# A change to a kernel

A Trainium2 kernel in Tile. Each change is traced through the code before it is run; then its result is given, and at the end why.

## The inputs

From the reference program:

~~~python
D_MODEL = 2048
BATCH = 1
SEQ = 512
DEPTH = 1
DEC_BATCH = 8
DEC_SEQ = 8
PAST_LEN = 2048
PAGE_SIZE = 128
ATT_HEADS = 8
ATT_HEAD_DIM = 128
ATT_WIDTH = ATT_HEADS * ATT_HEAD_DIM
DILATED_PATTERNS = ((128, 1), (512, 4), (2048, 16))
ATT_WINDOW_MAX = 2048
ATT_BLOCK = 128
ATT_SCALE = ATT_HEAD_DIM ** -0.5
N_REL_BUCKETS = 32
REL_MAX_DIST = 2048
SSM_WIDTH = 512
SSM_GROUP = 16
SSM_GROUPS = SSM_WIDTH // SSM_GROUP
SSM_STATE = 64
SGU_WIDTH = 512
SGU_HEADS = 4
SGU_HEAD_DIM = SGU_WIDTH // SGU_HEADS
SGU_CHUNK = 128
MIX_WIDTH = ATT_WIDTH + SSM_WIDTH + SGU_WIDTH
IN_COLS = 3 * ATT_WIDTH + SSM_WIDTH + 2 * SGU_WIDTH
FFN_HIDDEN = -((-8 * D_MODEL) // (3 * 256)) * 256
EPS = 1e-6
NEG_INF = -1e30
kernel_name = 'hybrid_dilated_s5_gmlp_decoder_step'
_first_inputs = setup_inputs
_narrow_inputs = setup_inputs
~~~

The reference program's inputs, by name, type and shape:

~~~text
x_prompt: float32 [1, 512, 2048]
x_sample: float32 [8, 8, 2048]
cache_attn_k: float32 [1, 8, 2048, 8, 128]
cache_attn_v: float32 [1, 8, 2048, 8, 128]
state_ssm_re: float32 [1, 8, 32, 64]
state_ssm_im: float32 [1, 8, 32, 64]
rel_bias: float32 [32, 8]
w_in: float32 [1, 2048, 4608]
w_out: float32 [1, 2048, 2048]
g_pre_mix: float32 [1, 2048]
g_post_mix: float32 [1, 2048]
g_mix_out: float32 [1, 2048]
ssm_lam_re: float32 [1, 32, 64]
ssm_lam_im: float32 [1, 32, 64]
ssm_log_step: float32 [1, 32]
ssm_b_re: float32 [1, 32, 64, 16]
ssm_b_im: float32 [1, 32, 64, 16]
ssm_c_re: float32 [1, 32, 16, 64]
ssm_c_im: float32 [1, 32, 16, 64]
ssm_d: float32 [1, 512]
ssm_w_glu: float32 [1, 512, 512]
ssm_b_glu: float32 [1, 512]
sgu_g: float32 [1, 512]
sgu_w: float32 [1, 4, 128, 128]
sgu_b: float32 [1, 4, 128]
g_pre_ffn: float32 [1, 2048]
g_post_ffn: float32 [1, 2048]
w_gate: float32 [1, 2048, 5632]
w_up: float32 [1, 2048, 5632]
w_down: float32 [1, 5632, 2048]
~~~

## The kernel

This version passes the check below. Parts that the changes do not touch are left out, as marked.

~~~python
import math
from contextlib import ExitStack
import numpy as np
import concourse.bass as bass
import concourse.tile as tile
from concourse import mybir
F32 = mybir.dt.float32
F32R = mybir.dt.float32r
I32 = mybir.dt.int32
AF = mybir.ActivationFunctionType
ALU = mybir.AluOpType
AX = mybir.AxisListType
PSUM = bass.MemoryType.PSUM
DRAM = bass.MemoryType.DRAM
P = 128
T = 576
HT = 288
NP_ = 512
EPS = 1e-6
ATT_SCALE = 128 ** -0.5
NEG = -1e30
FLOW = 3.0e38
NHID = 44
# ... lines 24 to 33 stand in the diff
    @property
    def t(self):
        return self.clk["PE"]
    def span(self, ap):
        name, dims = ap.tensor.name, list(ap.ap)
        lo = ap.offset
        if bass.MemoryType.DRAM not in str(ap.space):
            lo = lo % dims[0][0] if len(dims) > 1 and dims[0][0] > 0 else lo
            dims = dims[1:]
        return name, lo, lo + sum((n - 1) * abs(st) for st, n in dims) + 1
    def ready(self, ap, eng=None):
        name, lo, hi = self.span(ap)
        r = 0.0
        for a, b, e, w in self.writes.get(name, ()):
# ... lines 48 to 61 stand in the diff
            l.append((lo, hi, end, eng))
            self.writes[name] = l[-48:]
        if self.hold:
            self.end = max(self.end, end)
        return end
    def add(self, gen):
        s = [gen, self.t, False]
        self.streams.append(s)
        return s
    def _advance(self, s):
        self.end = 0.0
# ... lines 73 to 78 left out
        s[1] = self.end + 250.0
    def _pass(self):
        moved = False
        for s in list(self.streams):
            if s[2] or s[1] > self.t:
                continue
            if self.clk["DVE"] > self.t + 3000 or self.clk["ACT"] > self.t + 3000:
                continue
            c = sum(self.clk.values())
            self._advance(s)
            moved = moved or s[2] or sum(self.clk.values()) != c
# ... lines 90 to 94 left out
    def until(self, cond):
        n = 0
        while not cond():
            if not self._pass():
                n += 1
                assert n < 200000
                self.clk["PE"] += 100.0
    def drain(self, s=None):
        self.until((lambda: not self.streams) if s is None else (lambda: s[2]))
class Eng:
    def __init__(self, drv, eng, kind):
        self.drv, self.eng, self.kind = drv, eng, kind
    def __getattr__(self, fn):
        f = getattr(self.eng, fn)
        drv, kind = self.drv, self.kind
        def call(*args, **kw):
            r = f(*args, **kw)
            aps = [a for a in list(args) + list(kw.values()) if isinstance(a, bass.AP)]
            outs = [kw[k] for k in ("out", "accum_out") if isinstance(kw.get(k), bass.AP)]
            if "out" not in kw:
                outs.append(args[0])
            ins = [a for a in aps if not any(a is o for o in outs)]
            o = outs[0] if "out" in kw else args[0]
            n = max(1, math.prod(o.shape[1:]))
            if fn == "dma_start":
                b = o.shape[0] * n * 4.0
                run = list(o.ap)[-1][1] * 4.0 if list(o.ap)[-1][0] == 1 else 4.0
                drv.op("DMA", max(450.0, b / 360.0 * max(1.0, 512.0 / run)), outs, ins, 1600.0)
            elif kind == "PE":
                if fn == "transpose":
                    d = 30 + 0.62 * o.shape[0]
                elif kw["rhs"].dtype == F32R:
                    d = max(105, 0.4275 * n)
                elif o.shape[0] == 32:
# ... lines 129 to 131 left out
                drv.op("PE", d, outs, ins)
            elif kind == "DVE":
                if fn in ("tensor_copy", "tensor_scalar", "memset") and not any(bass.MemoryType.PSUM in str(a.space) for a in aps):
                    d = 68 + 0.53 * n
                elif fn == "scalar_tensor_tensor":
                    d = 62 + 1.16 * n
                elif fn == "tensor_tensor_reduce":
                    d = 130 + 1.07 * n
                elif fn == "tensor_reduce":
                    d = 70 + 1.07 * max(math.prod(a.shape[1:]) for a in ins)
                else:
                    d = 62 + 1.06 * n
                drv.op("DVE", d, outs, ins)
            elif kind == "ACT":
                drv.op("ACT", 170 + 0.84 * n + (90 if "accum_out" in kw else 0), outs, ins)
            else:
                drv.op("POOL", 100 + n, outs, ins)
            return r
        return call
class Slots:
    def __init__(self, tiles):
        self.free = list(tiles)
    def take(self):
        while not self.free:
            yield
        return self.free.pop(0)
    def take2(self):
        while len(self.free) < 2:
            yield
        return self.free.pop(0), self.free.pop(0)
    def give(self, *tiles):
        self.free.extend(tiles)
def build(tc, io, debug=None):
    nc = tc.nc
    es = ExitStack()
    es.enter_context(tc.manual_schedule())
    D = Driver()
    V, S, G, E, Q = (Eng(D, e, k) for e, k in ((nc.vector, "DVE"), (nc.scalar, "ACT"), (nc.gpsimd, "POOL"),
# ... lines 170 to 176 stand in the diff
    ap_ = es.enter_context(tc.tile_pool(name="ap", bufs=1, space=PSUM))
    stok = Slots([sp.tile([P, 512], F32, name="s%d" % i, tag="s%d" % i) for i in range(3)])
    accs = Slots([ap_.tile([P, 512], F32, name="acc")])
    def mm_tile():
        return mmp.tile([P, 2, 512], F32, name="mm", tag="mm")
    ident = cst.tile([P, P], F32, name="ident")
    ones = cst.tile([P, 1], F32, name="ones")
    gains = cst.tile([P, 5, 16], F32, name="gains")
    RS = cst.tile([P, T], F32, name="RS")
    sqacc = cst.tile([P, T], F32, name="sqacc")
    bglu = cst.tile([P, 4], F32, name="bglu")
    G_PRE, G_MIX, G_POST, G_FPRE, G_FPOST = range(5)
    mixd = dr.tile([16, P, T], F32, name="mixd")
    mbd = dr.tile([4, P, T], F32, name="mbd")
# ... lines 191 to 197 stand in the diff
    pieces = []
    for i in range(8):
        if i == 0:
            pieces.append(("A", io["wa"][0][:, :512]))
            pieces.append(("A", io["wa"][0][:, 512:]))
        else:
            pieces.append(("A", io["wa"][i]))
    for i in range(8):
        pieces.append(("B", io["wb"][i]))
    def tile_pieces(name, ap, *idx):
        pieces.append((name + (0,), ap[idx + (0,)]))
        pieces.append((name + (1,), ap[idx + (1,)]))
# ... lines 210 to 215 left out
    for m in range(16):
        pieces.append((("o1", m), io["wo"][m, 0]))
    for m in range(16):
        pieces.append((("o2", m), io["wo"][m, 1]))
    hid0 = 0
    for c, n in enumerate(CHUNKS):
        for i in range(n):
            hdn = hid0 + i
            if hdn == 0:
                for half in range(2):
                    for gu in range(2):
                        pieces.append((("gu", 0, gu, half), io["wgu"][0, gu, half]))
            else:
                for gu in range(2):
                    tile_pieces(("gu", hdn, gu), io["wgu"], hdn, gu)
        k0 = (n + 1) // 2
        for m in range(16):
            pieces.append((("dn", c, m, 0), io["wd%d" % c][m][:, :k0 * P]))
# ... lines 234 to 240 stand in the diff
        n = a.shape[1]
        r = wp.tile([P, n], F32, name="wr", tag="wr", bufs=2)
        Q.dma_start(r, a)
        PI["raw"].append((r, n))
    def split_next():
        r, n = PI["raw"][len(PI["split"])]
        hi = wp.tile([P, n], F32R, name="wh", tag="wh")
        lo = wp.tile([P, n], F32R, name="wl", tag="wl")
        S.activation(hi, r, AF.Copy)
        V.tensor_tensor(lo, r, hi.bitcast(F32), op=ALU.subtract)
        PI["split"].append((hi, lo))
    def pump(i):
        n = len(pieces)
        while len(PI["split"]) < min(i + SPLIT_AHEAD + 1, n):
# ... lines 255 to 257 left out
            while len(PI["raw"]) < min(len(PI["split"]) + 2, n):
# ... lines 259 to 266 left out
    def mm3(out, wh, wl, xh, xl, first, last):
        for n, (w, x) in enumerate(((wh, xh), (wh, xl), (wl, xh))):
            for b in range(2):
                E.matmul(out[b], lhsT=w, rhs=x[:, b * HT:(b + 1) * HT], start=first and n == 0,
                         stop=last and n == 2)
# ... lines 272 to 277 left out
    small = es.enter_context(tc.tile_pool(name="small", bufs=2))
    def rsqrt_small(v, n, bufs=2):
        y = small.tile([P, n], I32, name="rq_y", tag="rq_y%d" % n, bufs=bufs)
        hv = small.tile([P, n], F32, name="rq_h", tag="rq_h%d" % n, bufs=bufs)
        t = small.tile([P, n], F32, name="rq_t", tag="rq_t%d" % n, bufs=bufs)
        V.tensor_scalar(y, v.bitcast(I32), 1, None, op0=ALU.logical_shift_right)
# ... lines 284 to 293 left out
    def rs_chain(sq, dim, out, rs_keep=None):
        p, q = yield from stok.take2()
        for i in range(5):
            E.matmul(p[:, i:i + 1], lhsT=sq[:, tok(i)], rhs=ones, start=True, stop=True)
        yield
        v = small.tile([P, 5], F32, name="rv", tag="rv")
        V.tensor_scalar(v, p[:, :5], 1.0 / dim, EPS, op0=ALU.mult, op1=ALU.add)
        r = rsqrt_small(v, 5)
        if rs_keep is not None:
            V.tensor_copy(rs_keep, r)
        yield
        for i in range(4):
            E.matmul(q[:, i * P:(i + 1) * P], lhsT=r[:, i:i + 1].to_broadcast([P, P]), rhs=ident,
                     start=True, stop=True)
        E.matmul(p[:, 64:128], lhsT=r[:, 4:5].to_broadcast([P, P]), rhs=ident[:, 64:128],
                 start=True, stop=True)
        yield
        S.activation(out[:, :NP_], q, AF.Copy)
        S.activation(out[:, NP_:], p[:, 64:128], AF.Copy)
        stok.give(p, q)
        yield
    RSt = cst.tile([P, 5], F32, name="RSt")
    zsp = tc.tile_pool(name="zsp", bufs=1)
    zs_ = zsp.__enter__()
    early = tc.tile_pool(name="early", bufs=1, side="right")
    ep = early.__enter__()
    stp = tc.tile_pool(name="stp", bufs=2, side="right")
# ... lines 321 to 325 left out
    def split_x(k):
        g = gains[:, G_PRE, k:k + 1]
        S.activation(XH[:, k], xr[k], AF.Copy, scale=g)
        V.scalar_tensor_tensor(XL[:, k], xr[k], g, XH[:, k].bitcast(F32), op0=ALU.mult, op1=ALU.subtract)
        if k == 0:
            S.activation(sqacc, xr[k], AF.Square)
        else:
            q = st.tile([P, T], F32, name="xq", tag="xq", bufs=2)
            S.activation(q, xr[k], AF.Square)
# ... lines 335 to 343 left out
    G.memset(ones, 1.0)
# ... lines 345 to 351 left out
    class Later:
        def __init__(self, eng, ops):
            self.eng, self.ops = eng, ops
        def __getattr__(self, fn):
            return lambda *a, **k: self.ops.append(lambda: getattr(self.eng, fn)(*a, **k))
# ... lines 357 to 503 left out
    def setup_B(q):
        pr = prm[q]
# ... lines 506 to 514 left out
        V.tensor_tensor(ta, br, e1, op=ALU.mult)
        yield
        V.tensor_tensor(ba, bi, e2, op=ALU.mult)
        next_prm(q + 2)
        yield
        V.tensor_tensor(ba, ba, ta, op=ALU.add)
# ... lines 521 to 535 left out
    def setup_C(q):
        while len(y_done) < q - 1:
            yield
        pr = prm[4 + q]
# ... lines 540 to 552 left out
        V.tensor_tensor(ca, ca, ta, op=ALU.add)
# ... lines 554 to 596 left out
        while q not in BT or D.ready(BT[q][0]) > D.t:
# ... lines 598 to 661 left out
        while q not in h_done or q not in DT or D.ready(DT[q][0]) > D.t:
# ... lines 663 to 690 left out
    def glu():
# ... lines 692 to 702 left out
        for m in range(4):
# ... lines 704 to 716 left out
            sv = sg.rearrange("p (j k) -> p j k", j=8)
# ... lines 718 to 741 left out
        V.tensor_tensor(WS, WS, t1, op=ALU.add)
        swap(t2, h0)
        V.tensor_tensor(t2, t2, g["G8I"][:, :, 0:1].to_broadcast(sh), op=ALU.mult)
        V.tensor_tensor(WS, WS, t2, op=ALU.add)
# ... lines 746 to 750 left out
    stok.free = []
# ... lines 752 to 797 left out
    def chain_all():
        ub = D.add(u_bounce())
        yield from rs_chain(sqacc, 2048, RS, RSt)
        t = yield from utok.take()
        tv = t.rearrange("p (k j) -> p k j", j=8)
        V.tensor_tensor(tv[:, 8:72], RS[:, :NP_].rearrange("p (k j) -> p k j", j=8),
                        mk8[:, None, :].to_broadcast([P, 64, 8]), op=ALU.mult)
        V.tensor_tensor(tv[:, 0:8], RS[:, NP_:].rearrange("p (k j) -> p k j", j=8),
                        mk8[:, None, :].to_broadcast([P, 8, 8]), op=ALU.mult)
        V.tensor_reduce(RSu, tv, axis=AX.X, op=ALU.add)
        utok.give(t)
        while not ub[2]:
            yield
        for q in range(4):
            yield from stage_W(q)
            if q % 2:
                while "G8I" not in g:
# ... lines 815 to 822 left out
    sgp = tc.tile_pool(name="sgp", bufs=1, side="right")
    gp = sgp.__enter__()
    gB = gp.tile([P, 512], F32, name="gB")
    Q.dma_start(gB, io["sgu_g"].to_broadcast([P, 512]))
    wT = gp.tile([P, 4, P], F32, name="wT")
    Q.dma_start(wT, io["sgu_wT"])
    tru = utok.free.pop(0)
# ... lines 830 to 835 left out
    Q.dma_start(bsg, io["sgu_b"].to_broadcast([P, 4, P]))
    pa, pb = mm_tile(), mm_tile()
    pvs = [pa[:, 0], pa[:, 1], pb[:, 0], pb[:, 1], ax]
    for k in range(16):
# ... lines 840 to 843 left out
        if k == 4:
            V.tensor_tensor(wT, wT, tri[:, None, :].to_broadcast([P, 4, P]), op=ALU.mult)
            V.tensor_tensor(w8, w8, tri8[:, None, :].to_broadcast([P, 4, 64]), op=ALU.mult)
            utok.give(tru)
        for i in range(5):
            for n, (x, w) in enumerate(((XH, hi), (XL, hi), (XH, lo))):
                E.matmul(pvs[i], lhsT=x[:, k, tok(i)], rhs=w[:, k % 2], start=(k == 0 and n == 0),
                         stop=(k == 15 and n == 2))
            D.work()
    if debug: print("CLK B end", {k: int(v) for k, v in D.clk.items()})
    gv = []
    ln = [small.tile([P, 5], F32, name="ln%d" % i, tag="ln%d" % i) for i in range(3)]
    for i in range(5):
        gv.append(gp.tile([P, 512], F32, name="gv%d" % i))
    for i in range(2):
        V.tensor_scalar(gv[i], pvs[i], RSt[:, i:i + 1], None, op0=ALU.mult)
    for i in (2, 3, 4, 0, 1):
        src, sc = (gv[i], 1.0) if i < 2 else (pvs[i], RSt[:, i:i + 1])
        S.activation(gv[i], src, AF.Gelu_apprx_tanh, scale=sc, accum_out=ln[0][:, i:i + 1])
    accs.give(ax)
    def sgu_v():
        V.tensor_scalar(ln[0], ln[0], -1.0 / 512, None, op0=ALU.mult)
        yield
        sq = yield from utok.take()
        for i in range(5):
            S.activation(sq[:, :512], gv[i], AF.Square, bias=ln[0][:, i:i + 1], accum_out=ln[1][:, i:i + 1])
# ... lines 870 to 874 left out
        for i in (4, 0, 1, 2, 3):
            V.tensor_scalar(gv[i], gv[i], ln[0][:, i:i + 1], r[:, i:i + 1], op0=ALU.add, op1=ALU.mult)
            V.tensor_tensor(gv[i], gv[i], gB, op=ALU.mult)
            mix_s.append(D.add(sgu_mix(i)))
            yield
    def sgu_mix(i):
        yield
        while D.ready(gv[i]) > D.t:
# ... lines 883 to 885 left out
        p = yield from stok.take()
        m0 = yield from utok.take()
        mb = m0[:, :512].rearrange("p (h t) -> p h t", h=4)
        for h in range(4):
            if i < 4:
                E.matmul(p[:, h * P:(h + 1) * P], lhsT=gv[i][:, h * P:(h + 1) * P], rhs=wT[:, h], start=True, stop=True)
            else:
                E.matmul(p[:, h * 64:(h + 1) * 64], lhsT=gv[i][:, h * P:(h + 1) * P], rhs=w8[:, h], start=True, stop=True)
# ... lines 894 to 896 left out
        else:
            mv = mb.rearrange("p h t -> p (h t)")[:, :256]
            V.tensor_tensor(mv.rearrange("p (h n t) -> p h n t", h=4, n=8),
                            p[:, :256].rearrange("p (h n t) -> p h n t", h=4, n=8),
                            bsg[:, :, None, 0:8].to_broadcast([P, 4, 8, 8]), op=ALU.add)
        stok.give(p)
        yield
        if i < 4:
            Q.dma_start(mbd[:, :, i * P:(i + 1) * P].rearrange("h p t -> p h t"), mb)
        else:
            Q.dma_start(mbd[:, :, NP_:].rearrange("h p t -> p h t"), mv.rearrange("p (h t) -> p h t", h=4))
        utok.give(m0)
# ... lines 909 to 930 stand in the diff
        h2 = halves(ps)
        k = 0
        tot = sum(n for _, n in names)
        for nm, n in names:
            hi, lo = piece(nm)
            for kk in range(n):
                mm3(h2, hi[:, kk], lo[:, kk], XH[:, xk0 + k], XL[:, xk0 + k], k == 0, k == tot - 1)
                k += 1
# ... lines 939 to 941 left out
    def sgu_out(h, ps):
        gu = gp.tile([P, T], F32, name="gu", tag="gu", bufs=2)
        V.tensor_tensor(v2(gu), pv(ps), v2(RS), op=ALU.mult)
# ... lines 945 to 947 left out
        V.tensor_tensor(gu, gu, mb, op=ALU.mult)
        G.dma_start(mixd[4 + h], gu)
        add_sq(sgu_sq, gu, h == 0, gp.tile([P, T], F32, name="gq", tag="gq"))
    def dma_when(out, src):
        while D.ready(src) > D.t:
            yield
        Q.dma_start(out, src)
# ... lines 955 to 963 left out
    heads = [(h, w) for h in range(8) for w in range(3)]
    for h, w in heads[:3]:
# ... lines 966 to 970 left out
    gup = tc.tile_pool(name="gup", bufs=1, side="right")
# ... lines 972 to 979 left out
    while not ssm_s[2] and nh < 24:
        head_tile(*heads[nh])
        nh += 1
    if debug: print("heads before attention", nh, {k: int(v) for k, v in D.clk.items()})
    D.drain()
    if debug == "early":
        Q.dma_start(io["o_y"][0:4].rearrange("a p t -> p a t"), yd.rearrange("(a p) j k -> p a (j k)", a=4))
        Q.dma_start(io["dbg"][0:8], mixd[0:8])
        early.__exit__(None, None, None)
        zsp.__exit__(None, None, None)
        es.close()
        return
    early.__exit__(None, None, None)
    ppm = tc.tile_pool(name="ppm", bufs=1)
    pp = ppm.__enter__()
    spm = tc.tile_pool(name="spm", bufs=1, side="right")
    sq_ = spm.__enter__()
    att_sq = sq_.tile([P, T], F32, name="att_sq")
    QP = [sq_.tile([P, 2, 2, 4, 32], F32, name="QP%d" % i) for i in range(2)]
    KN = [sq_.tile([P, 2, 64], F32, name="KN%d" % i) for i in range(2)]
# ... lines 1000 to 1164 stand in the diff
            S.activation(sw, sw, AF.Exp, bias=mx[:, 5:6], accum_out=mx[:, 6:7])
            yield
            V.reciprocal(mx[:, 7:8], mx[:, 6:7])
            V.tensor_scalar(mx[:, 8:12], sel, mx[:, 7:8], None, op0=ALU.mult)
            pt = sq_.tile([P, 11, P], F32, name="Ps", tag="Ps")
            for b in range(3):
                p = yield from stok.take()
                for i in range(4 * b, min(4 * b + 4, 11)):
                    w = P if i < 10 else 64
                    E.transpose(p[:w, (i % 4) * P:(i % 4 + 1) * P], sw[:, i * P:i * P + w], ident)
                yield
                if b < 2:
                    S.activation(pt[:, 4 * b:4 * b + 4], p.rearrange("p (i r) -> p i r", i=4), AF.Copy)
                else:
                    S.activation(pt[:, 8:10], p[:, :256].rearrange("p (i r) -> p i r", i=2), AF.Copy)
                    S.activation(pt[:64, 10], p[:64, 256:384], AF.Copy)
                stok.give(p)
# ... lines 1182 to 1248 stand in the diff
        for w in range(3):
            src = (qd, io["o_k"], io["o_v"])[w][2 * pr:2 * pr + 2, :, NP_:]
            while D.ready(src) > D.t:
                yield
            Q.dma_start(t[:, w], src.rearrange("h p t -> p h t"))
        yield
        i = pr % 2
        for hh in range(2):
            for n4 in range(2):
                S.activation(QP[i][:, hh, n4, :, n4 * 16 + hh * 8:n4 * 16 + hh * 8 + 8],
# ... lines 1259 to 1265 stand in the diff
        yield
        S.activation(VN[i], p[:64, :256].rearrange("p (h e) -> p h e", h=2), AF.Copy)
# ... lines 1268 to 1278 stand in the diff
        spm.__exit__(None, None, None)
        ppm.__exit__(None, None, None)
        zsp.__exit__(None, None, None)
        es.close()
        return
    ppm.__exit__(None, None, None)
    zsp.__exit__(None, None, None)
    zp = tc.tile_pool(name="zp", bufs=1)
    zpool = zp.__enter__()
    Z2 = zpool.tile([P, 16, T], F32, name="Z2")
    mp = tc.tile_pool(name="mp", bufs=1)
    mpool = mp.__enter__()
    def mix_tile(k, rs):
        m = mpool.tile([P, T], F32, name="mx", tag="mx", bufs=3)
        Q.dma_start(m, mixd[k])
        if rs is not None:
            V.tensor_tensor(m, m, rs, op=ALU.mult)
        g = gains[:, G_MIX, k:k + 1]
        S.activation(XH[:, k], m, AF.Copy, scale=g)
# ... lines 1298 to 1301 left out
    for m in range(16):
        ps = main_tile([(("o1", m), 8)])
        S.activation(v2(Z2[:, m]), pv(ps), AF.Copy)
    D.drain()
    RSa = att_sq
    r_s = D.add(rs_chain(att_sq, 1024, RSa))
# ... lines 1308 to 1319 left out
    trp = tc.tile_pool(name="trp", bufs=1, side="right")
# ... lines 1321 to 1323 left out
    for k in range(16):
# ... lines 1325 to 1329 left out
        G.dma_start(x2d[k], x2)
        g = gains[:, G_FPRE, k:k + 1]
        S.activation(XH[:, k], x2, AF.Copy, scale=g)
# ... lines 1333 to 1343 left out
    ffm = tc.tile_pool(name="ffm", bufs=1, side="right")
# ... lines 1345 to 1349 left out
    for c, n in enumerate(CHUNKS):
        for i in range(n):
# ... lines 1352 to 1364 left out
            S.activation(AH[:, i], u1, AF.Copy)
# ... lines 1366 to 1394 left out
    es.close()
def _bucket(dist):
    dist = np.asarray(dist)
    df = np.maximum(dist, 1).astype(np.float32)
    large = 16 + (np.log(df / np.float32(16)) / np.float32(math.log(2048 / 16)) * np.float32(16)).astype(np.int32)
    return np.where(dist < 16, dist, np.minimum(large, 31))
def _count(d):
    return ((d >= 0) & (d <= 128)).astype(int) + ((d >= 0) & (d % 4 == 0) & (d <= 512)) + \
        ((d >= 0) & (d % 16 == 0) & (d <= 2048))
def _consts():
    f = np.float32
    c = {"ident": np.eye(P, dtype=f)}
    s = np.arange(P)
    c["tri"] = (s[:, None] <= s[None, :]).astype(f)
    r, q = np.arange(P) - 64, np.arange(64)
    c["tri8"] = ((r[:, None] >= 0) & (r[:, None] // 8 == q[None] // 8) & (r[:, None] % 8 <= q[None] % 8)).astype(f)
# ... lines 1411 to 1434 stand in the diff
def _lay(inp):
    f = np.float32
    a = {k: np.asarray(v) for k, v in inp.items()}
    o = dict(_consts())
    x = np.concatenate([a["x_prompt"].reshape(512, 2048), a["x_sample"].reshape(64, 2048)], 0)
    o["xT"] = x.T.reshape(16, P, T).transpose(1, 0, 2)
    w = a["w_in"][0]
    o["wa"] = w[:, 3072:3584].reshape(8, 2, P, 512).transpose(0, 2, 1, 3).reshape(8, P, 1024)
    o["wb"] = w[:, 4096:4608].reshape(8, 2, P, 512).transpose(0, 2, 1, 3).reshape(8, P, 1024)
    def tiles(w, nh=2):
        k, m = w.shape
        return w.reshape(nh, k // P // nh, P, m // P, P).transpose(3, 0, 2, 1, 4).reshape(m // P, nh, P, k // nh)
    o["wi"] = tiles(np.concatenate([w[:, :3072], w[:, 3584:4096]], 1))
    wo = a["w_out"][0]
    o["wo"] = tiles(np.concatenate([wo[1024:], wo[:1024]], 0))
    o["wgu"] = np.stack([tiles(a["w_gate"][0]), tiles(a["w_up"][0])], 1)
    wd = a["w_down"][0].reshape(NHID, P, 16, P)
    h0 = 0
    for c, n in enumerate(CHUNKS):
        o["wd%d" % c] = wd[h0:h0 + n].transpose(2, 1, 0, 3).reshape(16, P, n * P)
        h0 += n
    gm = a["g_mix_out"][0]
    o["gains"] = np.stack([v.reshape(16, P).T for v in (a["g_pre_mix"][0], np.concatenate([gm[1024:], gm[:1024]]),
                                                        a["g_post_mix"][0], a["g_pre_ffn"][0], a["g_post_ffn"][0])], 1)
    o["bglu"] = a["ssm_b_glu"][0].reshape(4, P).T
    o["wglu"] = a["ssm_w_glu"][0].reshape(4, P, 512).transpose(1, 0, 2)
    def dup(v):
        return np.concatenate([v, v], 0)
# ... lines 1463 to 1466 left out
    o["ssmb"] = np.stack([dup(b).reshape(P, 4, 8, 16) for b in bs], 0).reshape(2, 2, P, 4, 8, 16) \
        .transpose(0, 3, 2, 1, 4, 5)
    o["dsk"] = a["ssm_d"][0].reshape(32, 16).T
    o["h0"] = np.concatenate([a[k][0].transpose(2, 1, 0) for k in ("state_ssm_re", "state_ssm_im")], 0)
    o["sgu_g"] = a["sgu_g"]
    sw = a["sgu_w"][0]
    o["sgu_wT"] = sw.transpose(2, 0, 1)
    w8 = np.zeros((P, 4, 64), f)
    for n in range(8):
        w8[64 + n * 8:72 + n * 8, :, n * 8:n * 8 + 8] = sw[:, :8, :8].transpose(2, 0, 1)
    o["sgu_w8"] = w8
    o["sgu_b"] = a["sgu_b"]
    rel = a["rel_bias"]
# ... lines 1480 to 1492 stand in the diff
    k0 = 0
    for c, n in enumerate(KW):
        o["kt%d" % c] = ck[..., k0:k0 + n].reshape(4, 2, 2, P, 4 * n)
        k0 += n
    cv = a["cache_attn_v"][0][:, keep].reshape(2, 4, 10, P, 4, 2, P)
    o["vc"] = cv.transpose(4, 2, 3, 1, 0, 5, 6).reshape(4, 10, P, 2048)
    return {k: np.ascontiguousarray(v) for k, v in o.items()}
_OUTS = {"o_y": (16, P, T), "o_k": (8, P, T), "o_v": (8, P, T), "o_ssm_p": (P, 32), "o_ssm_s": (P, 32, 8),
         "o_sgu_v": (64, 512)}
def kernel(**inputs):
# ... lines 1503 to 1506 left out
    arrays, io = {}, {}
    for name, a in _lay(inputs).items():
        arrays[f"in_{name}_dram"] = a
        io[name] = nc.dram_tensor(f"in_{name}_dram", a.shape, mybir.dt.from_np(a.dtype), kind="ExternalInput").ap()
    for name, shape in _OUTS.items():
        io[name] = nc.dram_tensor(f"{name}_dram", shape, F32, kind="ExternalOutput").ap()
# ... lines 1513 to 1516 left out
    c = np.ascontiguousarray
    y = g["o_y"].reshape(2048, T).T
    k, v = (g[n].transpose(2, 0, 1) for n in ("o_k", "o_v"))
    sp, ss = g["o_ssm_p"], g["o_ssm_s"]
    return (c(y[:512]).reshape(1, 512, 2048), c(y[512:]).reshape(8, 8, 2048),
            c(k[:512]).reshape(1, 1, 512, 8, P), c(v[:512]).reshape(1, 1, 512, 8, P),
            c(sp[:64].T).reshape(1, 1, 32, 64), c(sp[64:].T).reshape(1, 1, 32, 64),
            c(k[512:]).reshape(1, 8, 8, 8, P), c(v[512:]).reshape(1, 8, 8, 8, P),
            c(ss[:64].transpose(2, 1, 0)).reshape(1, 8, 32, 64), c(ss[64:].transpose(2, 1, 0)).reshape(1, 8, 32, 64),
            c(g["o_sgu_v"]).reshape(1, 8, 8, 512))
~~~

## The check

Each version is built for the chip and then run in the instruction-level simulator with its race detector on. The run must end, and the outputs must be finite and agree with the reference within bounds. A version can fail by a data race, a semaphore race, a deadlock, NaN or inf, wrong values, a read of memory that it has not written, or a refusal by the build. The simulator fills memory that was never written with NaN and refuses most reads of bytes that still belong to an earlier tile. Tile gives a tile its slot at its first write; tiles of one tag take their slots in the order in which the code first writes them, while other ready work may be reordered; a deadlock over slots is found when the kernel is built.

## Change 1, to the kernel above

~~~diff
--- before.py
+++ after.py
@@ -24,10 +24,13 @@
 CHUNKS = [9, 9, 9, 9, 8]
 MAGIC = 12582912.0
 KW = [512, 256, 512]
+TBW = 648
+NKV = 6
 class Driver:
     def __init__(self):
         self.clk = {"PE": 0.0, "DVE": 0.0, "ACT": 0.0, "POOL": 0.0, "DMA": 0.0}
         self.writes = {}
+        self.reads = {}
         self.streams = []
         self.end = 0.0
         self.hold = True
@@ -48,14 +51,23 @@
             if a < hi and lo < b:
                 r = max(r, e + (130.0 if w == eng else 220.0))
         return r
+    def free(self, ap):
+        return self.reads.get(ap.tensor.name, 0.0)
     def op(self, eng, dur, outs, ins, fixed=0.0):
         start = self.clk[eng]
         for a in ins:
             start = max(start, self.ready(a, eng))
+        if eng == "DMA":
+            for a in outs:
+                if bass.MemoryType.DRAM not in str(a.space):
+                    start = max(start, self.free(a))
         end = start + dur
         self.clk[eng] = end
         if eng == "DMA":
             end += fixed
+        for a in ins:
+            n = a.tensor.name
+            self.reads[n] = max(self.reads.get(n, 0.0), end + 100.0)
         for o in outs:
             name, lo, hi = self.span(o)
             l = [x for x in self.writes.get(name, ()) if not (lo <= x[0] and x[1] <= hi)]
@@ -170,7 +182,7 @@
                                                (nc.tensor, "PE"), (nc.sync, "SP")))
     cst = es.enter_context(tc.tile_pool(name="cst", bufs=1))
     xp = es.enter_context(tc.tile_pool(name="xp", bufs=1))
-    wp = es.enter_context(tc.tile_pool(name="wp", bufs=3))
+    wp = es.enter_context(tc.tile_pool(name="wp", bufs=2))
     dr = es.enter_context(tc.tile_pool(name="dr", bufs=1, space=DRAM))
     mmp = es.enter_context(tc.tile_pool(name="mmp", bufs=2, space=PSUM))
     sp = es.enter_context(tc.tile_pool(name="sp", bufs=1, space=PSUM))
@@ -191,7 +203,7 @@
     x2d = dr.tile([16, P, T], F32, name="x2d")
     ud = dr.tile([512, 8, 72], F32, name="ud")
     yd = dr.tile([512, 8, 72], F32, name="yd")
-    tbd = dr.tile([8, P, 640], F32, name="tbd")
+    tbd = dr.tile([8, P, TBW], F32, name="tbd")
     qd = dr.tile([8, P, T], F32, name="qd")
     XH = xp.tile([P, 16, T], F32R, name="XH")
     XL = xp.tile([P, 16, T], F32R, name="XL")
@@ -234,7 +246,7 @@
             pieces.append((("dn", c, m, 1), io["wd%d" % c][m][:, k0 * P:]))
         hid0 += n
     PI = {"raw": [], "split": []}
-    SPLIT_AHEAD = 2
+    SPLIT_AHEAD = 1
     cur = [0]
     def raw_load():
         a = pieces[len(PI["raw"])][1]
@@ -909,22 +921,22 @@
     mix_s = []
     sgu_s = D.add(sgu_v())
     def bias_tables(pool):
-        ohp = pool.tile([32, 640], F32, name="ohp")
+        ohp = pool.tile([32, TBW], F32, name="ohp")
         rel = pool.tile([32, 8], F32, name="rel")
-        lnp = pool.tile([8, 640], F32, name="lnp")
+        lnp = pool.tile([8, TBW], F32, name="lnp")
         Q.dma_start(ohp, io["ohp"])
         Q.dma_start(rel, io["rel"])
-        Q.dma_start(lnp, io["lncp"].to_broadcast([8, 640]))
+        Q.dma_start(lnp, io["lncp"].to_broadcast([8, TBW]))
         yield
         p, q = yield from stok.take2()
         E.matmul(p[:8], lhsT=rel, rhs=ohp[:, :512], start=True, stop=True)
-        E.matmul(q[:8, :P], lhsT=rel, rhs=ohp[:, 512:], start=True, stop=True)
+        E.matmul(q[:8, :TBW - 512], lhsT=rel, rhs=ohp[:, 512:], start=True, stop=True)
         yield
         V.tensor_tensor(lnp[:, :512], p[:8], lnp[:, :512], op=ALU.add)
-        V.tensor_tensor(lnp[:, 512:], q[:8, :P], lnp[:, 512:], op=ALU.add)
+        V.tensor_tensor(lnp[:, 512:], q[:8, :TBW - 512], lnp[:, 512:], op=ALU.add)
         stok.give(p, q)
         yield
-        Q.dma_start(tbd, lnp[:, None, :].to_broadcast([8, P, 640]))
+        Q.dma_start(tbd, lnp[:, None, :].to_broadcast([8, P, TBW]))
         yield
     def main_tile(names, xk0=0):
         ps = mm_tile()
@@ -1000,165 +1012,148 @@
     VN = [sq_.tile([64, 2, P], F32, name="VN%d" % i) for i in range(2)]
     for q in QP:
         G.memset(q, 0.0)
-    ohb = sq_.tile([P, 2, 520], F32, name="ohb")
-    Q.dma_start(ohb, io["ohb"])
     oha = sq_.tile([32, 96], F32, name="oha")
     Q.dma_start(oha, io["oha"])
-    masks = sq_.tile([P, 584], F32, name="masks")
+    masks = sq_.tile([P, 72], F32, name="masks")
     Q.dma_start(masks, io["masks"])
     sel = sq_.tile([P, 4], F32, name="sel")
     Q.dma_start(sel, io["sel"])
+    rrow = sq_.tile([32, 4, P], F32, name="rrow")
+    Q.dma_start(rrow, io["relrow"])
     psw = Slots([pp.tile([P, 1280], F32, name="Sp")])
     ptw = Slots([pp.tile([P, 1280], F32, name="Pt")])
     OFQ = [0, 128, 384, 768]
     OFK = [0, 512, 896, 1152]
     vn_ready = {}
     ztok = Slots([tuple(pp.tile([P, T], F32, name="z%s%d" % (c, i)) for c in "qkv") for i in range(2)])
-    def prompt_stream(h, z):
+    def wait_all(ss):
+        while not all(x[2] for x in ss):
+            yield
+    def prompt_scores(h, z, vt, st4, sw):
         zq, zk, zv = z
-        pr, hh = divmod(h, 2)
         tb = pp.tile([P, 512], F32, name="tb", tag="tb", bufs=2)
-        Q.dma_start(tb, bass.AP(tensor=tbd.tensor, offset=tbd.offset + h * P * 640 + 127, ap=[[639, P], [1, 512]]))
-        vt = pp.tile([P, 4, P], F32, name="vt", tag="vt", bufs=1)
-        p = yield from stok.take()
-        for c in range(4):
-            E.transpose(p[:, c * P:(c + 1) * P], zv[:, c * P:(c + 1) * P], ident)
-        yield
-        S.activation(vt, p.rearrange("p (c e) -> p c e", c=4), AF.Copy)
-        stok.give(p)
-        yield
-        sw = yield from psw.take()
-        st4 = small.tile([P, 4, 4], F32, name="st4", tag="st4")
-        for qb in range(4):
-            n = P * (qb + 1)
-            sv = sw[:, OFQ[qb]:OFQ[qb] + n]
+        Q.dma_start(tb, bass.AP(tensor=tbd.tensor, offset=tbd.offset + h * P * TBW + 135, ap=[[TBW - 1, P], [1, 512]]))
+        def values():
             p = yield from stok.take()
-            E.matmul(p[:, :n], lhsT=zq[:, qb * P:(qb + 1) * P], rhs=zk[:, :n], start=True, stop=True)
-            yield
-            V.tensor_tensor_reduce(sv, p[:, :n], tb[:, 512 - n:512], 1.0, -FLOW, op0=ALU.add, op1=ALU.max,
-                                   accum_out=st4[:, 0, qb:qb + 1])
+            for c in range(4):
+                E.transpose(p[:, c * P:(c + 1) * P], zv[:, c * P:(c + 1) * P], ident)
+            yield
+            S.activation(vt, p.rearrange("p (c e) -> p c e", c=4), AF.Copy)
             stok.give(p)
-            V.tensor_scalar(st4[:, 1, qb:qb + 1], st4[:, 0, qb:qb + 1], -1.0, None, op0=ALU.mult)
-            yield
-            S.activation(sv, sv, AF.Exp, bias=st4[:, 1, qb:qb + 1], accum_out=st4[:, 2, qb:qb + 1])
-            yield
-            V.reciprocal(st4[:, 3, qb:qb + 1], st4[:, 2, qb:qb + 1])
-            V.tensor_scalar(sv, sv, st4[:, 3, qb:qb + 1], None, op0=ALU.mult)
-            yield
+        def rows(qbs):
+            yield
+            for qb in qbs:
+                n = P * (qb + 1)
+                sv = sw[:, OFQ[qb]:OFQ[qb] + n]
+                p = yield from stok.take()
+                E.matmul(p[:, :n], lhsT=zq[:, qb * P:(qb + 1) * P], rhs=zk[:, :n], start=True, stop=True)
+                yield
+                V.tensor_tensor_reduce(sv, p[:, :n], tb[:, 512 - n:512], 1.0, -FLOW, op0=ALU.add, op1=ALU.max,
+                                       accum_out=st4[:, 0, qb:qb + 1])
+                stok.give(p)
+                V.tensor_scalar(st4[:, 1, qb:qb + 1], st4[:, 0, qb:qb + 1], -1.0, None, op0=ALU.mult)
+                yield
+                S.activation(sv, sv, AF.Exp, bias=st4[:, 1, qb:qb + 1], accum_out=st4[:, 2, qb:qb + 1])
+                yield
+                V.reciprocal(st4[:, 3, qb:qb + 1], st4[:, 2, qb:qb + 1])
+                V.tensor_scalar(sv, sv, st4[:, 3, qb:qb + 1], None, op0=ALU.mult)
+                yield
+        yield from wait_all([D.add(rows((3, 0))), D.add(rows((2, 1))), D.add(values())])
+        ztok.give(z)
+    def prompt_out(h, vt, sw):
         pt = yield from ptw.take()
-        for kb in range(4):
-            p = yield from stok.take()
-            for qb in range(kb, 4):
-                E.transpose(p[:, (qb - kb) * P:(qb - kb + 1) * P],
-                            sw[:, OFQ[qb] + kb * P:OFQ[qb] + (kb + 1) * P], ident)
-            n = P * (4 - kb)
-            yield
-            S.activation(pt[:, OFK[kb]:OFK[kb] + n], p[:, :n], AF.Copy)
-            stok.give(p)
-            yield
+        def turn(kbs):
+            for kb in kbs:
+                p = yield from stok.take()
+                for qb in range(kb, 4):
+                    E.transpose(p[:, (qb - kb) * P:(qb - kb + 1) * P],
+                                sw[:, OFQ[qb] + kb * P:OFQ[qb] + (kb + 1) * P], ident)
+                n = P * (4 - kb)
+                yield
+                S.activation(pt[:, OFK[kb]:OFK[kb] + n], p[:, :n], AF.Copy)
+                stok.give(p)
+                yield
+        yield from wait_all([D.add(turn((0, 3))), D.add(turn((1, 2)))])
         psw.give(sw)
         p = yield from stok.take()
         for kb in (3, 2, 1, 0):
             n = P * (4 - kb)
             E.matmul(p[:, kb * P:], lhsT=vt[:, kb], rhs=pt[:, OFK[kb]:OFK[kb] + n], start=(kb == 3),
                      stop=(kb == 0), skip_group_check=True)
-            yield
+        yield
         ptw.give(pt)
         ot = pp.tile([P, NP_], F32, name="ot", tag="ot", bufs=2)
         S.activation(ot, p, AF.Copy)
-        q = pp.tile([P, NP_], F32, name="oq", tag="oq", bufs=1)
+        stok.give(p)
+        yield
+        Q.dma_start(mixd[8 + h][:, :NP_], ot)
         if h == 0:
-            S.activation(att_sq[:, :NP_], p, AF.Square)
+            S.activation(att_sq[:, :NP_], ot, AF.Square)
         else:
-            S.activation(q, p, AF.Square)
+            q = pp.tile([P, NP_], F32, name="oq", tag="oq", bufs=1)
+            S.activation(q, ot, AF.Square)
             V.tensor_tensor(att_sq[:, :NP_], att_sq[:, :NP_], q, op=ALU.add)
-        stok.give(p)
-        G.dma_start(mixd[8 + h][:, :NP_], ot)
-        ztok.give(z)
-        yield
-    KV = {"i": 0, "t": []}
+        yield
+    kvs = Slots([sq_.tile([P, 1024], F32, name="kv%d" % i) for i in range(NKV)])
     kv_src = []
     for pr in range(4):
         for c in range(3):
             for hh in range(2):
                 for n4 in range(2):
-                    kv_src.append((io["kt%d" % c][pr, hh, n4], 4 * KW[c]))
+                    a = io["kt%d" % c][pr, hh, n4]
+                    kv_src += [a[:, i:i + 1024] for i in range(0, 4 * KW[c], 1024)]
         for t in range(10):
-            kv_src.append((io["vc"][pr, t], 2048))
+            kv_src += [io["vc"][pr, t][:, i:i + 1024] for i in (0, 1024)]
+    kv_in = []
     def kv_load():
-        i = len(KV["t"])
-        if i >= len(kv_src):
-            return
-        a, n = kv_src[i]
-        t = sq_.tile([P, 2048], F32, name="kv", tag="kv", bufs=2)
-        Q.dma_start(t[:, :n], a)
-        KV["t"].append(t[:, :n])
+        for a in kv_src:
+            t = yield from kvs.take()
+            while D.free(t) > D.t:
+                yield
+            Q.dma_start(t, a)
+            kv_in.append(t)
     def kv_get():
-        i = KV["i"]
-        KV["i"] += 1
-        while len(KV["t"]) < i + 2 and len(KV["t"]) < len(kv_src):
-            kv_load()
-        while D.ready(KV["t"][i]) > D.t:
-            yield
-        return KV["t"][i]
+        while not kv_in or D.ready(kv_in[0]) > D.t:
+            yield
+        return kv_in.pop(0)
     qk_ready = {}
-    pair_done = []
     def sample_all():
         D.add(pair_in(0))
         for pr in range(4):
-            rsel = sq_.tile([P, 2, P], F32, name="rsel", tag="rsel")
-            Q.dma_start(rsel, io["relsel"][pr])
-            rrow = sq_.tile([32, P], F32, name="rrow", tag="rrow")
-            Q.dma_start(rrow, io["relrow"][pr])
             while not qk_ready.get(pr):
                 yield
-            if pr < 3:
-                D.add(pair_in(pr + 1))
             qp, kn, vn = QP[pr % 2], KN[pr % 2], VN[pr % 2]
+            bm, bc = qk_ready[pr]
             sw = sq_.tile([P, 1344], F32, name="Ss", tag="Ss")
             mx = small.tile([P, 12], F32, name="smx", tag="smx")
             off = 0
             for c in range(4):
                 n = (KW + [64])[c]
                 p = yield from stok.take()
-                if c < 2:
-                    E.matmul(p[:, :n], lhsT=rrow, rhs=oha[:, 64 * c:64 * c + n // 8, None].to_broadcast([32, n // 8, 8]),
-                             start=True, stop=False)
-                    yield
-                elif c == 2:
-                    for kt in range(2):
-                        E.matmul(p, lhsT=rsel[:, kt], rhs=ohb[:, kt, :512], start=(kt == 0), stop=False)
-                        yield
-                else:
-                    for kt in range(2):
-                        E.matmul(p[:, :64], lhsT=rsel[:, kt], rhs=ohb[:, kt, None, 512:520].to_broadcast([P, 8, 8]),
-                                 start=(kt == 0), stop=False)
-                    yield
                 for hh in range(2):
                     for n4 in range(2):
-                        last = hh == 1 and n4 == 1
+                        first, last = hh == 0 and n4 == 0, hh == 1 and n4 == 1
                         if c < 3:
-                            kt_ = yield from kv_get()
-                            kt_ = kt_.rearrange("p (j k) -> p j k", j=4)
-                            for j in range(4):
-                                E.matmul(p[32 * j:32 * j + 32, :n], lhsT=qp[:, hh, n4, j], rhs=kt_[:, j],
-                                         start=False, stop=last)
-                            yield
+                            per = 1024 // n
+                            for j0 in range(0, 4, per):
+                                kt_ = yield from kv_get()
+                                for j in range(j0, j0 + per):
+                                    E.matmul(p[32 * j:32 * j + 32, :n], lhsT=qp[:, hh, n4, j],
+                                             rhs=kt_[:, (j - j0) * n:(j - j0 + 1) * n], start=first, stop=last)
+                                kvs.give(kt_)
+                                yield
                         else:
                             E.matmul(p[:, :64], lhsT=qp[:, hh, n4].rearrange("p j r -> p (j r)"), rhs=kn[:, hh],
-                                     start=False, stop=last)
-                            yield
+                                     start=first, stop=last)
+                yield
                 ov, pvv = sw[:, off:off + n], p[:, :n]
-                if c < 2:
-                    ov = ov.rearrange("p (a t) -> p a t", t=8)
-                    pvv = pvv.rearrange("p (a t) -> p a t", t=8)
-                    mk = masks[:, None, 0:8].to_broadcast([P, n // 8, 8])
-                else:
-                    mk = masks[:, 8:520] if c == 2 else masks[:, 520:584]
+                mk = bm[:, off:off + n] if c < 2 else (bc[:, :512] if c == 2 else bm[:, 768:])
                 V.tensor_tensor_reduce(ov, pvv, mk, 1.0, -FLOW, op0=ALU.add, op1=ALU.max, accum_out=mx[:, c:c + 1])
                 stok.give(p)
                 off += n
                 yield
+            if pr < 3:
+                D.add(pair_in(pr + 1))
             V.tensor_reduce(mx[:, 4:5], mx[:, 0:4], axis=AX.X, op=ALU.max)
             V.tensor_scalar(mx[:, 5:6], mx[:, 4:5], -1.0, None, op0=ALU.mult)
             yield
@@ -1182,67 +1177,88 @@
                 yield
             acc = yield from accs.take()
             for t in range(10):
-                v = yield from kv_get()
-                v = v.rearrange("p (j x) -> p j x", j=4)
-                for j in range(4):
-                    E.matmul(acc[32 * j:32 * j + 32], lhsT=pt[:, t, 32 * j:32 * j + 32], rhs=v[:, j],
-                             start=(t == 0), stop=False, skip_group_check=True)
-                yield
+                for j0 in (0, 2):
+                    v = yield from kv_get()
+                    for j in (j0, j0 + 1):
+                        E.matmul(acc[32 * j:32 * j + 32], lhsT=pt[:, t, 32 * j:32 * j + 32],
+                                 rhs=v[:, (j - j0) * 512:(j - j0 + 1) * 512],
+                                 start=(t == 0), stop=False, skip_group_check=True)
+                    kvs.give(v)
+                    yield
             while not vn_ready.get(pr):
                 yield
             E.matmul(acc, lhsT=pt[:64, 10], rhs=vn[:, None].to_broadcast([64, 2, 2, P]), start=False, stop=True,
                      skip_group_check=True)
             yield
-            od = sq_.tile([P, P], F32, name="od", tag="od")
-            V.tensor_scalar(od, acc[:, :P], mx[:, 8:9], None, op0=ALU.mult)
-            for r in range(1, 4):
-                V.scalar_tensor_tensor(od, acc[:, r * P:(r + 1) * P], mx[:, 8 + r:9 + r], od, op0=ALU.mult, op1=ALU.add)
-            accs.give(acc)
-            pair_done.append(pr)
-            yield
-            p = yield from stok.take()
-            E.transpose(p[:, :P], od, ident)
-            yield
-            osb = sq_.tile([P, 2, 64], F32, name="osb", tag="osb")
-            src = p[:, :P].rearrange("p (j a h t) -> p j a h t", j=4, a=2, h=2)
-            for hh in range(2):
-                S.activation(osb[:, hh].rearrange("p (a j t) -> p j a t", a=2, j=4), src[:, :, :, hh], AF.Copy)
-            stok.give(p)
-            yield
-            G.dma_start(mixd[8 + 2 * pr:10 + 2 * pr, :, NP_:].rearrange("h p t -> p h t"), osb)
-            if pr == 0:
-                S.activation(att_sq[:, NP_:], osb[:, 0], AF.Square)
-            for hh in range(1 if pr == 0 else 0, 2):
-                q = sq_.tile([P, 64], F32, name="osq", tag="osq")
-                S.activation(q, osb[:, hh], AF.Square)
-                V.tensor_tensor(att_sq[:, NP_:], att_sq[:, NP_:], q, op=ALU.add)
-            yield
-    def prompt_all():
-        nxt = yield from load_z(0)
-        for h in range(8):
-            z = nxt
-            ld = D.add(pre_z(h + 1)) if h < 7 else None
-            yield from prompt_stream(h, z)
-            if ld is not None:
-                while not ld[2]:
-                    yield
-                nxt = zpre.pop()
-    zpre = []
-    def pre_z(h):
-        z = yield from load_z(h)
-        zpre.append(z)
+            D.add(sample_out(pr, acc, mx))
+    def sample_out(pr, acc, mx):
+        od = sq_.tile([P, P], F32, name="od", tag="od")
+        V.tensor_scalar(od, acc[:, :P], mx[:, 8:9], None, op0=ALU.mult)
+        for r in range(1, 4):
+            V.scalar_tensor_tensor(od, acc[:, r * P:(r + 1) * P], mx[:, 8 + r:9 + r], od, op0=ALU.mult, op1=ALU.add)
+        accs.give(acc)
+        yield
+        p = yield from stok.take()
+        E.transpose(p[:, :P], od, ident)
+        yield
+        osb = sq_.tile([P, 2, 64], F32, name="osb", tag="osb")
+        src = p[:, :P].rearrange("p (j a h t) -> p j a h t", j=4, a=2, h=2)
+        for hh in range(2):
+            S.activation(osb[:, hh].rearrange("p (a j t) -> p j a t", a=2, j=4), src[:, :, :, hh], AF.Copy)
+        stok.give(p)
+        yield
+        Q.dma_start(mixd[8 + 2 * pr:10 + 2 * pr, :, NP_:].rearrange("h p t -> p h t"), osb)
+        if pr == 0:
+            S.activation(att_sq[:, NP_:], osb[:, 0], AF.Square)
+        for hh in range(1 if pr == 0 else 0, 2):
+            q = sq_.tile([P, 64], F32, name="osq", tag="osq")
+            S.activation(q, osb[:, hh], AF.Square)
+            V.tensor_tensor(att_sq[:, NP_:], att_sq[:, NP_:], q, op=ALU.add)
+        yield
     def load_z(h):
         z = yield from ztok.take()
         for w in range(3):
             while (h, w) not in z_at or not z_at[h, w][2]:
                 yield
             src = (qd, io["o_k"], io["o_v"])[w][h]
-            while D.ready(src) > D.t:
+            while max(D.ready(src), D.free(z[w])) > D.t:
                 yield
             Q.dma_start(z[w], src)
-        yield
-        return z
+        zpre.append(z)
+    zpre = []
+    def prompt_all():
+        ld = D.add(load_z(0))
+        outs = []
+        for h in range(8):
+            yield from wait_all([ld])
+            z = zpre.pop()
+            if h < 7:
+                ld = D.add(load_z(h + 1))
+            while D.ready(z[2]) > D.t:
+                yield
+            sw = yield from psw.take()
+            vt = pp.tile([P, 4, P], F32, name="vt", tag="vt", bufs=2)
+            st4 = small.tile([P, 4, 4], F32, name="st4", tag="st4")
+            yield from prompt_scores(h, z, vt, st4, sw)
+            outs.append(D.add(prompt_out(h, vt, sw)))
+        yield from wait_all(outs)
     def pair_in(pr):
+        bc = sq_.tile([P, 520], F32, name="bc", tag="bc")
+        for jn in range(8):
+            Q.dma_start(bc[16 * jn:16 * jn + 16],
+                        bass.AP(tensor=tbd.tensor, offset=tbd.offset + 2 * pr * P * TBW + 7,
+                                ap=[[P * TBW, 2], [TBW - 1, 8], [1, 520]]))
+        bm = sq_.tile([P, 832], F32, name="bm", tag="bm")
+        p = yield from stok.take()
+        E.matmul(p[:, :96], lhsT=rrow[:, pr], rhs=oha, start=True, stop=True)
+        yield
+        V.tensor_tensor(bm[:, :768].rearrange("p (a t) -> p a t", t=8), masks[:, None, :8].to_broadcast([P, 96, 8]),
+                        p[:, :96, None].to_broadcast([P, 96, 8]), op=ALU.add)
+        stok.give(p)
+        yield
+        V.tensor_tensor(bm[:, 768:].rearrange("p (n t) -> p n t", t=8), masks[:, 8:].rearrange("p (n t) -> p n t", t=8),
+                        bc[:, None, 512:].to_broadcast([P, 8, 8]), op=ALU.add)
+        yield
         while not all((2 * pr + hh, w) in z_at and z_at[2 * pr + hh, w][2] for hh in range(2) for w in range(3)):
             yield
         t = sq_.tile([P, 3, 2, 64], F32, name="zsm", tag="zsm")
@@ -1259,7 +1275,7 @@
                              t[:, 0, hh, 32 * n4:32 * n4 + 32].rearrange("p (j t) -> p j t", j=4), AF.Copy)
         S.activation(KN[i], t[:, 1], AF.Copy)
         yield
-        qk_ready[pr] = True
+        qk_ready[pr] = bm, bc
         p = yield from stok.take()
         for hh in range(2):
             E.transpose(p[:64, hh * P:(hh + 1) * P], t[:, 2, hh], ident)
@@ -1268,11 +1284,14 @@
         stok.give(p)
         vn_ready[pr] = True
         yield
+    kvl_s = D.add(kv_load())
+    sam_s = D.add(sample_all())
     prs = D.add(prompt_all())
-    sam_s = D.add(sample_all())
     for h, w in heads[nh:]:
         head_tile(h, w)
+    if debug: print("heads done", {k: int(v) for k, v in D.clk.items()})
     D.drain(prs)
+    if debug: print("prompts done", {k: int(v) for k, v in D.clk.items()})
     if debug == "phase1":
         D.drain()
         Q.dma_start(io["dbg"], mixd)
@@ -1411,24 +1430,14 @@
     def lnc(d):
         n = _count(d)
         return np.where(n > 0, np.log(np.maximum(n, 1)), NEG).astype(f)
-    y = 511 - np.arange(640)
+    y = 519 - np.arange(TBW)
     c["ohp"] = ((_bucket(np.maximum(y, 0))[None] == np.arange(32)[:, None]) & (y >= 0)[None]).astype(f)
     c["lncp"] = lnc(y)[None]
     rows = np.arange(P)
     tr, nr = rows % 8, (rows // 16 % 2) * 4 + rows // 32
-    i = np.arange(512)
-    ohb = np.zeros((2, 4, 32, 520), f)
-    for t in range(8):
-        d = np.concatenate([512 + t - i, t - np.arange(8)])
-        ohb[t // 4, t % 4, _bucket(np.maximum(d, 0)), np.arange(520)] = (d >= 0)
-    c["ohb"] = np.ascontiguousarray(ohb.reshape(2, P, 520).transpose(1, 0, 2))
     c["oha"] = (_bucket(2048 - 16 * np.arange(48 * 2))[None] == np.arange(32)[:, None]).astype(f)
-    mask = np.full((P, 8 + 512 + 64), NEG, f)
-    mask[:, :8] = np.where(tr[:, None] == np.arange(8)[None], 0, NEG)
-    mask[:, 8:520] = lnc(512 + tr[:, None] - i[None])
-    kn = np.arange(64)
-    mask[:, 520:] = np.where(nr[:, None] == kn[None] // 8, lnc(tr[:, None] - kn[None] % 8), NEG)
-    c["masks"] = mask
+    c["masks"] = np.concatenate([np.where(tr[:, None] == np.arange(8)[None], 0, NEG),
+                                 np.where(nr[:, None] == np.arange(64)[None] // 8, 0, NEG)], 1).astype(f)
     c["mk8"] = (rows[:, None] % 8 == np.arange(8)[None]).astype(f)
     c["sel"] = (rows[:, None] // 8 % 4 == np.arange(4)[None]).astype(f)
     return c
@@ -1480,13 +1489,10 @@
     o["rel"] = rel
     rows = np.arange(P)
     hr, tr = rows // 8 % 2, rows % 8
-    rsel = np.zeros((4, 2, 4, 32, P), f)
-    rrow = np.zeros((4, 32, P), f)
+    rrow = np.zeros((32, 4, P), f)
     for pr in range(4):
         for r in range(P):
-            rsel[pr, tr[r] // 4, tr[r] % 4, :, r] = rel[:, 2 * pr + hr[r]]
-            rrow[pr, :, r] = rel[:, 2 * pr + hr[r]]
-    o["relsel"] = rsel.reshape(4, 2, P, P).transpose(0, 2, 1, 3)
+            rrow[:, pr, r] = rel[:, 2 * pr + hr[r]]
     o["relrow"] = rrow
     keep = np.concatenate([np.arange(1536).reshape(96, 16)[:, :8].ravel(), np.arange(1536, 2048)])
     ck = a["cache_attn_k"][0][:, keep].reshape(2, 4, 1280, 4, 2, P).transpose(3, 4, 0, 5, 1, 2)
~~~

### Trace

1. Hunks in order.
- `TBW = 648`, `NKV = 6`; Driver gains `reads` and `free`: emission timing only.
- `wp` bufs 3 to 2 and `SPLIT_AHEAD` 2 to 1: tags wh, wl.
- `tbd` becomes [8, P, 648]; `bias_tables` widens, second matmul has 136 columns.
- `ohb` and `rsel` go; `masks` becomes [P, 72]; `rrow` becomes [32, 4, P].
- `prompt_stream` splits into `prompt_scores` and `prompt_out` with sub-streams; `tb` pattern changes; `vt` bufs 2.
- Tag kv is replaced by six [P, 1024] tiles in `kvs`.
- Bias matmuls leave `sample_all`; score matmuls take `start=first`; `pair_in(pr + 1)` moves later; `sample_out` splits off.
- `pair_in` gains `bc` (eight DMAs from `tbd`) and `bm`.
- Host constants: `y = 519 - arange(TBW)`, new `masks`, new `relrow` layout.

2. Weight slots. Does tag wh run short? `pump(i)` splits up to `i + SPLIT_AHEAD + 1`: at i = 0 pieces 0 and 1, at i = 5 pieces up to 6. Two slots hold pieces i and i+1, and piece i+1 takes the slot of piece i-1, whose `mm3` readers are traced before the next `piece(nm)` in `main_tile`. The body of `piece` is left out. The ratio of slots to look-ahead fits on the printed lines.

3. Prompt table. Row h of `tbd` holds B[x] for distance 519 - x, repeated on 128 rows of 648. `tb[p, i]` reads offset 135 + 647p + i, which is row p, column 135 - p + i. The range is 8 (p = 127, i = 0) to 646 (p = 0, i = 511), inside 648. Distance is 384 + p - i. For qb = 0, n = 128, i = 384 + k gives p - k; for qb = 3, i = k gives 384 + p - k. Both are query minus key. `q[:8, :136]` fits one bank.

4. The `bc` DMA shapes. The destination is `bc[16 * jn:16 * jn + 16]`, shape [16, 520]; the source has counts [2, 8, 520]. Both hold 8320 elements in the order hh, t, i, with 520 contiguous elements last. The SBUF side takes its partitions from dim 0 only, as the Trainium skill, "DMA: Bandwidth & Descriptors", requires, and the three-level pattern is on the DRAM side. Partitions 0 to 127 are all written over jn = 0..7. For pr = 3 the largest offset is head 7, 7 + 7·647 + 519 = 5055 into a block of 82944. In bounds.

5. The `bc` values. Partition 16jn + 8hh + t reads row t, column 7 - t + i, distance 512 + t - i. This equals the old `512 + t - i` with `hr = rows // 8 % 2`, `tr = rows % 8`. For i = 512 + s the distance is t - s, the old `t - arange(8)`. The table already contains `lnc`, since `lnp` adds `lncp`, so the old `mask[:, 8:520]` is covered, and negative distances give NEG. Does `tbd` exist before this read? `D.drain()` precedes `early.__exit__`, so earlier streams are traced out; the line that starts `bias_tables` is left out. The builder also tracks the hand-built AP by its tensor `tbd.tensor`, the form `tb` uses.

6. `bm`. The matmul writes `p[:, :96]` from `rrow[:, pr]` [32, 128] and `oha` [32, 96], both DMA-loaded before. `bm[:, :768]` is mask[t] + p[a], one PSUM input only. Chunk 0 (off 0, n 512) uses a = 0..63; chunk 1 (off 512, n 256) uses a = 64..95, the old `oha[:, 64:96]`. `bm[:, 768:]` is the nr mask plus `bc[:, 512:520]`; the worst sum is -2e30, finite in fp32 and above `-FLOW`. All 832 columns are written before `qk_ready[pr] = bm, bc`.

7. Slots of bc and bm, one each. Can pair pr+1 overwrite them early? `D.add(pair_in(pr + 1))` now follows the c loop, after the last `tensor_tensor_reduce` that reads `mk`. The release therefore precedes the next first write in trace order. `QP[i]`, `KN[i]` alternate; `VN[pr % 2]` is rewritten by `pair_in(pr + 2)`, added after pair pr's final matmul.

8. PSUM start flags. Do four `start=True` matmuls in one bank wipe each other? For c = 0, per = 2: at (hh, n4) = (0, 0) the matmuls j = 0..3 write partitions 32j..32j+31, each with start. The Trainium skill, "PSUM — Partial Sum Buffer", limits the cleared bits to the quadrants written, so each j clears its own only. The next three (hh, n4) accumulate. The outputs differ in column tile, not row tile, so the shared bank is legal. For c = 3 one 128-partition group starts at first.

9. KV order. Per pair: c = 0 has 4·512 = 2048 columns, two tiles per (hh, n4), 8 in all; c = 1 has 1024, one tile, per = 4, 4 in all; c = 2 has 8; values have 20. The consumer takes 2, 1, 2 tiles per (hh, n4) and 2 per t: 40 against 40. Tile j0 = 2 holds columns 1024..2047, blocks j = 2, 3. `kvs.give` follows the reading matmuls, so the refill DMA is traced after them and Tile orders the write. `kv_load` blocks in `take` after six loads, and `kv_get` only waits on modelled time.

10. Stream waits. `stok` has three banks. `rows` holds one across a single yield; `turn`, `values` and `pair_in` likewise. `sample_all` holds one while waiting on `kv_get`, which needs no bank. `prompt_out` holds `ptw`, takes banks in `turn`, gives `psw` afterwards; `prompt_all` takes `psw` holding no bank. `acc` is returned by `sample_out` before its first yield. No cycle forms.

11. Tag slots in the prompt path. `vt` for head h+2 needs head h's slot. Head h+1 gives `psw` only after taking `ptw`, which head h gives after its PV matmuls, the last readers of `vt`. `st4` is finished inside `prompt_scores`; `ztok.give(z)` follows `wait_all`. `mx` has two slots and `sample_out(pr)` reads it before `acc` is given, so before pair pr+2 starts.

12. Output matmuls. kb = 3, 2, 1, 0 are now back to back: start at kb = 3 clears the bank, kb = 2 overwrites 256..383 and adds on 384..511, down to kb = 0. `att_sq` now squares `ot`, a copy of p. Head order of the first write likely holds: head h+1 takes `ptw` only after head h gives it, one yield before head h's square; pair order likely holds too, since pair pr+1 takes `acc` only after `sample_out(pr)` gives it.

13. Space per partition. Pool wp drops one wh and one wl slot; at 1024 or more columns that is at least 8192 bytes. Pool spm adds 8192 (kv), 1536 (rrow), 2080 (bc), 3328 (bm) and drops 4160, 2048, 1024: net +7904. Pool ppm adds 2048 for `vt`. Net growth is at most 1760 bytes, and the total cannot be formed.

14. Removed names. `pair_done`, `KV`, `ohb`, `relsel` have no printed use left. `pair_in` waits on `z_at`, filled by `head_tile`, which the main loop still runs.

15. Weighing. Indices, start flags, tile counts and slot hand-overs all close on printed lines. The riskiest new access is the `bc` read of `tbd` through a hand-built pattern; `ap=[[P * TBW, 2], [TBW - 1, 8], [1, 520]]` with offset 7 closes bounds and values, and `D.add(pair_in(pr + 1))` after the c loop closes the slot reuse. The residual risks are a build refusal of the [16, 520] against [2, 8, 520] DMA or of space. The version is expected to pass.

Verdict before the run: it passes the check (chance of passing: 66 in 100).

### Result

The version passed the check.

## Why change 1 passed

A near version deadlocked:

~~~text
DeadlockException: Deadlock detected!
Tile bc_3487 (needed by I-3488, InstDMACopy from kernel.py::123) is waiting for a slot of tag 'bc' (without tag= or offset=, a tile's tag is its name) of pool 'spm' (bufs=1); all of that tag's slots are held by bc_3235.
Tile bm_3496 (needed by I-3548, InstTensorTensor from kernel.py::123) is waiting for a slot of tag 'bm' (without tag= or offset=, a tile's tag is its name) of pool 'spm' (bufs=1); all of that tag's slots are held by bm_3244.
If the tiles on a line above must be live at the same time, raise bufs= for their tag or give some of them another tag.
  line 1519, in kernel: with _tile.TileContext(nc) as tc:
~~~

From that version to this one:

~~~diff
--- before.py
+++ after.py
@@ -1091,5 +1091,5 @@
             S.activation(att_sq[:, :NP_], ot, AF.Square)
         else:
-            q = pp.tile([P, NP_], F32, name="oq", tag="ot", bufs=2)
+            q = pp.tile([P, NP_], F32, name="oq", tag="oq", bufs=1)
             S.activation(q, ot, AF.Square)
             V.tensor_tensor(att_sq[:, :NP_], att_sq[:, :NP_], q, op=ALU.add)
@@ -1125,6 +1125,4 @@
             qp, kn, vn = QP[pr % 2], KN[pr % 2], VN[pr % 2]
             bm, bc = qk_ready[pr]
-            if pr < 3:
-                D.add(pair_in(pr + 1))
             sw = sq_.tile([P, 1344], F32, name="Ss", tag="Ss")
             mx = small.tile([P, 12], F32, name="smx", tag="smx")
@@ -1155,4 +1153,6 @@
                 off += n
                 yield
+            if pr < 3:
+                D.add(pair_in(pr + 1))
             V.tensor_reduce(mx[:, 4:5], mx[:, 0:4], axis=AX.X, op=ALU.max)
             V.tensor_scalar(mx[:, 5:6], mx[:, 4:5], -1.0, None, op0=ALU.mult)
~~~

The tightest place is the pair of new single-slot tags `bc` and `bm` in pool `spm` (bufs=1). `pair_in(pr)` writes them, and `sample_all` reads them as `mk` in `V.tensor_tensor_reduce`: `bc[:, :512]` at c = 2, `bm` at c = 0, 1 and 3.

The deciding rule comes from the message: a new tile of a tag waits until a slot of that tag is free. `if pr < 3: D.add(pair_in(pr + 1))` stands after the c loop, so all four readers are traced before the next pair's first writes.

The near version had that call right after `bm, bc = qk_ready[pr]`. The build reported bc_3487 (I-3488, a DMA) waiting on bc_3235, and bm_3496 (I-3548, a tensor_tensor) waiting on bm_3244. In the printed code only `pair_in` makes tiles of these tags, one of each per pair, so the holders are the previous pair's tiles. The likely cycle: the `bm` write sits on VectorE ahead of the reduces that free the slot, and the `bc` DMAs sit on `Q` ahead of the `kv_load` DMAs those reduces depend on. That build gave no program. The near version also differed in giving `q` the tag `ot`; the message names neither `ot` nor `oq`.

The early call also stood in the kernel before this change. There `pair_in` had no `bc` or `bm`, and `QP`, `KN` and `VN` alternate by `pr % 2`. The chip is not run.

The trace in hindsight. The forecast was right. Step 7 decided it, naming the `D.add(pair_in(pr + 1))` placement whose reversal deadlocks.

Step 9 is false in "`kv_get` only waits on modelled time": the loop is `while not kv_in or ...`, so it also waits for `kv_load` to trace a DMA. The outcome holds, since `kvs.give` frees tiles for it.

The numbers recount: columns 8 to 646, 8320, 5055, 82944, 40 tiles, +7904, 1760. Step 13 leaves out that `ohp` and `lnp` each grow by 8 columns, 32 bytes per partition.

The result settles step 15's doubts: the build accepted the [16, 520] against [2, 8, 520] DMA, and space sufficed. Step 2 rested on the left-out `piece`; step 5 on the left-out start of `bias_tables` and a guess about how the builder tracks the hand-built pattern. Step 10's three banks rested on the left-out lines after `stok.free = []`, and step 14 on the left-out body of `head_tile`.

To carry over. When a change adds single-slot tagged tiles to a prefetch stream such as `pair_in`, check that the next trip's stream is started only after the last reader of the current tiles has been traced, above all when writer and readers share an engine.
